# A change to a kernel

A Trainium2 kernel in raw Bass. Each change is traced through the code before it is run; then its result is given, and at the end why.

## The inputs

From the reference program:

~~~python
D_MODEL = 1024
BATCH = 1
SEQ = 1024
DEPTH = 1
DEC_BATCH = 8
DEC_SEQ = 4
PAST_LEN = 8192
PAGE_SIZE = 128
HEAD_DIM = 64
N_HEADS = 8
D_ATTN = N_HEADS * HEAD_DIM
D_CONV = D_MODEL - D_ATTN
CONV_WIDTH = 3
WINDOWS = (128, 512, 2048)
DILATIONS = (1, 4, 16)
MAX_WINDOW = max(WINDOWS)
Q_BLOCK = 128
D_IN = 3 * D_ATTN + 3 * D_CONV
D_FF = -(-8 * D_MODEL // (3 * 256)) * 256
RMS_EPS = 1e-6
ATTN_SCALE = HEAD_DIM ** -0.5
NEG_INF = -1e30
kernel_name = "hymba_longnet_shortconv_step"
_drawn_inputs = setup_inputs
def setup_inputs(seed: int = 0) -> dict:
    key = jax.random.key(seed)
    ks = jax.random.split(key, 16)
    f32 = jnp.float32
    n_buf = min(MAX_WINDOW, PAST_LEN)
    def nrm(k, shape, scale):
        return jax.random.normal(k, shape, f32) * scale
    return {
        'x_prompt': nrm(ks[0], (BATCH, SEQ, D_MODEL), 1.0),
        'x_sample': nrm(ks[1], (DEC_BATCH, DEC_SEQ, D_MODEL), 1.0),
        'state_attn_k': nrm(ks[2], (DEPTH, DEC_BATCH, n_buf, N_HEADS, HEAD_DIM), 1.0),
        'state_attn_v': nrm(ks[3], (DEPTH, DEC_BATCH, n_buf, N_HEADS, HEAD_DIM), 1.0),
        'state_conv': nrm(ks[4], (DEPTH, DEC_BATCH, CONV_WIDTH - 1, D_CONV), 1.0),
        'norm_mix_g': 1.0 + nrm(ks[5], (DEPTH, D_MODEL), 0.01),
        'w_in': nrm(ks[6], (DEPTH, D_MODEL, D_IN), D_MODEL ** -0.5),
        'w_conv': nrm(ks[7], (DEPTH, CONV_WIDTH, D_CONV), CONV_WIDTH ** -0.5),
        'w_out': nrm(ks[8], (DEPTH, D_ATTN + D_CONV, D_MODEL), (D_ATTN + D_CONV) ** -0.5),
        'norm_ffn_g': 1.0 + nrm(ks[9], (DEPTH, D_MODEL), 0.01),
        'w_gate': nrm(ks[10], (DEPTH, D_MODEL, D_FF), D_MODEL ** -0.5),
        'w_up': nrm(ks[11], (DEPTH, D_MODEL, D_FF), D_MODEL ** -0.5),
        'w_down': nrm(ks[12], (DEPTH, D_FF, D_MODEL), D_FF ** -0.5),
        'norm_final_g': 1.0 + nrm(ks[13], (D_MODEL,), 0.01),
    }
def setup_inputs(seed=0):
    import zlib
    import numpy as np
    out = dict(_drawn_inputs(seed))
    spreads = {}
    factors = {'norm_mix_g': 3.827,
     'norm_ffn_g': 39.864,
     'norm_final_g': 30.028,
     'state_attn_k': 2.942,
     'state_attn_v': 3.572}
    for name, (base, spread) in spreads.items():
        noise = np.random.default_rng([zlib.crc32(name.encode()), seed]).standard_normal(out[name].shape)
        drawn = base * np.exp(spread * noise) if base else spread * noise
        out[name] = __import__('jax').numpy.asarray(drawn.astype(out[name].dtype))
    for name, factor in factors.items():
        out[name] = (out[name] * factor).astype(out[name].dtype)
    return out
~~~

## The kernel

This version passes the check below. Parts that the changes do not touch are left out, as marked.

~~~python
from contextlib import ExitStack
import numpy as np
import concourse.bass as bass
from concourse import mybir
F32 = mybir.dt.float32
F32R = mybir.dt.float32r
I32 = mybir.dt.int32
I16 = mybir.dt.int16
ALU = mybir.AluOpType
ACT = mybir.ActivationFunctionType
AX = mybir.AxisListType
P = 128
D = 1024
KT = D // P
# ... lines 15 to 17 left out
TOK = PROMPT + SAMP
NC = 3
CH = TOK // NC
# ... lines 21 to 48 left out
def build(nc, xT, w, gains, taps, conv_state, state_k, state_v, yT, kT, v_out, conv_tail):
    with ExitStack() as ctx:
        def sb(name, shape, dt=F32):
            return ctx.enter_context(nc.sbuf_tensor(name, shape, dt))
        def sem(name):
            return ctx.enter_context(nc.semaphore(name))
# ... lines 55 to 69 left out
        out32 = sb("out32", [P, 4, CH])
# ... lines 71 to 75 left out
        g_sb = sb("g_sb", [P, 3, KT])
# ... lines 77 to 97 left out
        res = resid[:, :].rearrange("p (k t) -> p k t", k=KT)
# ... lines 99 to 102 left out
        sq6 = [sq[i // NC][:, CH * (i % NC):CH * (i % NC) + CH] for i in range(6)]
# ... lines 104 to 113 left out
        bias_h = [[work[:, 0:1024], work[:, TOK:TOK + 1024]],
                  [out32[:, :, :].rearrange("p a t -> p (a t)")[:, 0:1024], work[:, 2 * TOK:2 * TOK + 1024]]]
# ... lines 116 to 120 left out
        s_row = out32[:, :, :].rearrange("p a t -> p (a t)")[:, 0:ROW]
        o_b = resid[:, 0:512]
        stack = [resid[:, 5376:8448], late[:, 1, 4:8, :].rearrange("p k t -> p (k t)")[:, 0:3072]]
        st_q = [s[:, 0:1024] for s in stack]
        st_k = [s[:, 1024:2048] for s in stack]
        st_v = [s[:, 2048:3072].rearrange("p (k e) -> p k e", k=KT) for s in stack]
        late_p = late[:, 0, 4:8, :].rearrange("p k t -> p (k t)")
        p_turn = [[v_buf[:, b, :].rearrange("p (k t) -> p k t", k=KT) for b in range(2)],
                  [late_p[:, 2048 * b:2048 * b + 2048].rearrange("p (k t) -> p k t", k=KT) for b in range(2)]]
        recip = [[q_blk[:, t, 4 * h:4 * h + 4, :].rearrange("p b x -> p (b x)") for h in range(2)] for t in range(4)]
        o_mixed = [s_turn[:, 4 + 2 * b:6 + 2 * b, :].rearrange("p a t -> p (a t)") for b in range(2)]
        def prow(t, h):
            i = t % KT
            n = P * (i + 1)
            if i == 0:
                return out32[:, :, :].rearrange("p a t -> p (a t)")[:, 1024 + P * h:1024 + P * h + P]
            if i == 1:
                return s_turn[:, 2 * h:2 * h + 2, :].rearrange("p a t -> p (a t)")
            base, room = ((3840, 768), (0, 896), (1792, 1024))[(i - 2) % 3]
            return resid[:, base + room * h:base + room * h + n]
        ps = ctx.enter_context(nc.psum_tensor("ps", [P, 8, 512], F32))
        q_d = nc.dram_tensor("q_d", [4, P, TOK], F32).ap()
        consts_in, part_in = sem("consts_in"), sem("part_in")
        x_in = [sem(f"x_in{k}") for k in range(KT)]
        w_in = [sem(f"w_in{i}") for i in range(STAGE)]
        rows_stored = [sem(f"rows_stored{i}") for i in range(OUT_RING)]
        k_ld, v_ld = [sem("k_ld0"), sem("k_ld1")], [sem("v_ld0"), sem("v_ld1")]
        qk_in, v_in = [sem("qk_in0"), sem("qk_in1")], [sem("v_in0"), sem("v_in1")]
        x2_in = [sem(f"x2_in{k}") for k in range(KT)]
        y_out = sem("y_out")
        made = sem("made")
        w_split, part_split = sem("w_split"), sem("part_split")
        pool_chain = sem("pool_chain")
# ... lines 154 to 159 stand in the diff
        s_scored, s_turned, s_pv, s_chan = sem("s_scored"), sem("s_turned"), sem("s_pv"), sem("s_chan")
        scored, turned, pv_done = sem("scored"), sem("turned"), sem("pv_done")
        sq_done, root, hi_done = sem("sq_done"), sem("root"), sem("hi_done")
        row_copied, val_copied, h_copied, conv_hi = sem("row_copied"), sem("val_copied"), sem("h_copied"), sem("conv_hi")
        s_exped, s_copied = sem("s_exped"), sem("s_copied")
        exped, act_copied, mix_hi, v_kept = sem("exped"), sem("act_copied"), sem("mix_hi"), sem("v_kept")
        h_sq, silu_done, hid_hi = sem("h_sq"), sem("silu_done"), sem("hid_hi")
        dve_chain = sem("dve_chain")
        mean_sq, y_done, lo_done = sem("mean_sq"), sem("y_done"), sem("lo_done")
        kept, own_put = sem("kept"), sem("own_put")
        c_used, b_used, tail_done = sem("c_used"), sem("b_used"), sem("tail_done")
        s_biased, s_weighed, s_kept, s_mixed = sem("s_biased"), sem("s_weighed"), sem("s_kept"), sem("s_mixed")
        biased, rec_done = sem("biased"), sem("rec_done")
        dve_copied, mixed, mix_lo = sem("dve_copied"), sem("mixed"), sem("mix_lo")
        h_done, h_ss = sem("h_done"), sem("h_ss")
        last_cols, last_mean, last_root, last_rec, last_diag, last_spread = (
            sem(n) for n in ("last_cols", "last_mean", "last_root", "last_rec", "last_diag", "last_spread"))
        hidden, hid_lo, added = sem("hidden"), sem("hid_lo"), sem("added")
        block = ctx.enter_context(nc.Block())
        def norm_slot(i):
            return out32[:, 2 + i % 2, :]
        def cols(c):
            return slice(CH * c, CH * (c + 1))
        def fill_tiles(f):
            t, h, k0, nk = FILLS[f]
            if h == 2:
                return o_mixed[(t // 2 - 1) % 2], ps[:, 4 + f % 3, 0:256]
            return (p_turn[h][t // 2 % 2][:, k0:k0 + nk, P * (t % 2):P * (t % 2) + P],
                    ps[:, 4 + f % 3, 0:P * nk].rearrange("p (k t) -> p k t", k=nk))
        @block.sync
        def _(sp):
            def unit(u, slot=None):
                if slot is not None or u >= STAGE:
                    sp.wait_ge(w_split, 2 * (u - STAGE) + 2)
                s = u % STAGE if slot is None else slot
                sp.dma_start(w_stage[:, s, :], w[u]).then_inc(w_in[s], 16)
            sp.dma_start(g_sb[:, :, :], gains).then_inc(x_in[0], 16)
            sp.dma_start(res[:, 0, :], xT[:, 0, :]).then_inc(x_in[0], 16)
            sp.dma_start(w_stage[:, 0, 0:256], w[0][:, 0:256]).then_inc(part_in, 16)
            sp.dma_start(res[:, 1, :], xT[:, 1, :]).then_inc(x_in[1], 16)
            sp.dma_start(w_stage[:, 0, 256:1024], w[0][:, 256:1024]).then_inc(w_in[0], 16)
            for k in range(2, KT):
                sp.dma_start(res[:, k, :], xT[:, k, :]).then_inc(x_in[k], 16)
            sp.dma_start(taps_sb[:, :, :], taps).then_inc(consts_in, 16)
            sp.dma_start(cst_sb[:, :, :, :], conv_state).then_inc(consts_in, 16)
            for u in range(1, 4):
                unit(u)
            def load_keys(m):
                b, hp = divmod(m, 4)
                if m >= 2:
                    sp.wait_ge(s_scored, m - 1)
                sp.dma_start(k_ring[m % 2][:, :, SAMP * (1 - b):SAMP * (1 - b) + KEYS],
                             state_k[hp, :, 4 * b:4 * b + 4, :]).then_inc(k_ld[m % 2], 16)
            def load_values(n):
                b, i = divmod(n, KBLK)
                if n >= 2:
                    sp.wait_ge(s_pv, n - 1)
                sp.dma_start(v_ring[n % 2], state_v[i, :, 4 * b:4 * b + 4, :]).then_inc(v_ld[n % 2], 16)
            for u in range(QK_UNITS):
                for j in range(NC * u, NC * u + NC):
                    n, c = QK_ORDER[j]
                    sp.wait_ge(row_copied, j + 1)
                    sp.dma_start((q_d[n] if n < 4 else kT[n - 4])[:, cols(c)],
                                 out32[:, j % OUT_RING, :]).then_inc(rows_stored[j % OUT_RING], 16)
                for n in {5: (9, 10), 6: (11, 12), 7: (13,)}.get(u, (u + 4,)):
                    unit(n)
                if u in FIRST_KEYS_BEHIND:
                    sp.wait_ge(raw_lo, KT)
                    sp.wait_ge(sq_done, KT)
                    load_keys(FIRST_KEYS_BEHIND.index(u))
            for i in range(V_JOBS):
                j, (tt, vb) = QK_JOBS + i, divmod(i, 2)
                m = P if tt < VT - 1 else SAMP
                sp.wait_ge(val_copied, i + 1)
                sp.dma_start(v_out[tt * P:tt * P + m, 256 * vb:256 * vb + 256],
                             out32[0:m, j % OUT_RING, 0:256]).then_inc(rows_stored[j % OUT_RING], 16)
# ... lines 236 to 240 left out
            sp.wait_ge(job_done, QK_JOBS + V_JOBS)
# ... lines 242 to 264 left out
                    load_values(13)
            unit(25)
            def load_queries_keys(g):
                sp.dma_start(st_q[g % 2], q_d[g, :, 0:PROMPT]).then_inc(qk_in[g % 2], 16)
                sp.dma_start(st_k[g % 2], kT[g, :, 0:PROMPT]).then_inc(qk_in[g % 2], 16)
            def load_pair_values(g):
                sp.dma_start(st_v[g % 2], v_out[0:PROMPT, P * g:P * g + P].rearrange("(k p) n -> p k n", p=P)
                             ).then_inc(v_in[g % 2], 16)
            for s in range(OUT_RING):
                sp.wait_ge(rows_stored[s], 16 * ROWS_STORED[s])
            sp.wait_ge(s_scored, 8)
            sp.wait_ge(s_biased, 2)
            load_queries_keys(0)
            load_pair_values(0)
            unit(26)
            sp.wait_ge(job_done, IN_JOBS)
            load_queries_keys(1)
            load_pair_values(1)
            for g in (2, 3):
                unit(25 + g)
                sp.wait_ge(scored, KT * (g - 1))
                load_queries_keys(g)
                sp.wait_ge(pv_done, 4 * (g - 1))
                load_pair_values(g)
            sp.wait_ge(turned, fills_through(STEPS))
            for k in range(KT):
                sp.dma_start(res[:, k, :], xT[:, k, :]).then_inc(x2_in[k], 16)
            for u in range(OUT0 + 3 + STAGE, 37):
                unit(u)
            with sp.Fori(0, 10) as it:
                for s in range(6):
                    unit(6 * it + 37 + s, (37 + s) % STAGE)
# ... lines 297 to 303 stand in the diff
            sp.wait_ge(y_out, 16 * (NC * KT + 1))
        @block.gpsimd
        def _(pool):
            chain = Chain(pool, pool_chain)
            chain(pool.memset(ident[:, :], 0.0))
            pool.memset(ones[:, :], 1.0).then_inc(made, 1)
            chain(pool.affine_select(out=ident[:, :], in_=ident[:, :], compare_op=ALU.not_equal, fill=1.0,
                                     base=0, pattern=[[-1, P]], channel_multiplier=1))
            def split(u, slot, stage, arrived, released, hi=None, lo=None):
                pool.wait_ge(w_in[stage], arrived)
                if released is not None:
                    pool.wait_ge(job_done, released)
                    pool.tensor_tensor(gate_cell[:, 0:1], ones[:, 0:1], ones[:, 0:1], ALU.mult)
                hi, lo = (w_hi[:, slot, :], w_lo[:, slot, :]) if hi is None else (hi, lo)
                pool.tensor_copy(hi, w_stage[:, stage, :]).then_inc(w_split, 1)
                pool.wait_ge(w_split, 2 * u + 1)
                pool.tensor_tensor(lo, w_stage[:, stage, :], f32(hi), ALU.subtract).then_inc(w_split, 1)
            def straight(u):
                if QK_UNITS < u < CONV0:
                    split(u, None, u % STAGE, 16 * (u // STAGE + 1), None, v_hi[u - QK_UNITS], v_lo[u - QK_UNITS])
                    return
                if u in (FFN0 + 3, UNITS - 1):
                    split(u, None, u % STAGE, 16 * (u // STAGE + 1), None, last_hi, last_lo)
                    return
                before = FFN0 if u == FFN0 + 6 else u - 2 * RING if CONV0 <= u < CONV0 + 2 else u - RING
                if u == CONV0 + 2:
                    before = QK_UNITS
                split(u, u % RING, u % STAGE, 16 * (u // STAGE + 1), jobs_through(before) if u >= RING else None)
            pool.wait_ge(part_in, 16)
            pool.tensor_copy(w_hi[:, 0, 0:256], w_stage[:, 0, 0:256]).then_inc(part_split, 1)
            pool.wait_ge(part_split, 1)
            pool.tensor_tensor(w_lo[:, 0, 0:256], w_stage[:, 0, 0:256], f32(w_hi[:, 0, 0:256]), ALU.subtract
# ... lines 336 to 358 left out
            def spread_reciprocals(t):
# ... lines 360 to 364 left out
                for h in range(2):
                    x = 2 * (t % 4) + h
                    pool.tensor_scalar(recip[t % 4][h], ident[:, :], row_rec[:, x:x + 1], None, ALU.mult).then_inc(spread, 1)
# ... lines 368 to 381 left out
                    straight(OUT0 + 1)
                if t == 2 * KT:
                    straight(OUT0 + 2)
            for u in range(STEPS // 2 - 3, STEPS // 2):
                mixed_low(u)
            def hidden_low(it, u):
                g, half = lows_behind(u)
                if g is None:
                    return
                for i in range(NC * half, NC * half + NC):
                    f, c = divmod(i, NC)
                    pool.wait_ge(hid_hi, 12 * it + 6 * g + i + 1)
                    pool.tensor_tensor(pair_lo[:, 2 * (g % 2) + f, cols(c)], silu[:, f, cols(c)],
                                       f32(pair_hi[:, 2 * (g % 2) + f, cols(c)]), ALU.subtract).then_inc(hid_lo, 1)
            pool.wait_ge(pv_done, STEPS // 2)
            for u in range(OUT0 + 3, FFN0 + 16):
                if u == FFN0 + 1:
                    pool.wait_ge(lo_done, KT)
                straight(u)
                hidden_low(0, u)
            with pool.Fori(0, 4) as it:
                for s in range(12):
                    u = FFN0 + 16 + s
                    split(12 * it + u, u % RING, u % STAGE, 96 * it + 16 * (u // STAGE + 1),
                          72 * it + jobs_through(u - RING))
                    hidden_low(it, u)
            straight(UNITS - 2)
            hidden_low(0, UNITS - 2)
            straight(UNITS - 1)
            for j, (n, c) in enumerate(LAST_ORDER[:-2]):
                pool.wait_ge(h_sq, NC * KT + j + 1)
                if n == 0:
                    pool.tensor_copy(ssum[:, cols(c)], sq6[j % 6]).then_inc(last_ss, 1)
# ... lines 415 to 420 stand in the diff
                pe.wait_ge(w_split, 2 * u + 2)
            def three_pass(out, unit_slot, k, wcols, rhs_hi, rhs_lo, first, last):
                w = (last_hi, last_lo) if unit_slot is None else (w_hi[:, unit_slot], w_lo[:, unit_slot])
                hi, lo = w[0][:, wcols], w[1][:, wcols]
                pe.matmul(out, hi, rhs_hi, start=first, stop=False)
                pe.matmul(out, hi, rhs_lo, start=False, stop=False)
                return pe.matmul(out, lo, rhs_hi, start=False, stop=last)
            def tile_job(bank, c, slot, lows=None):
                for k in range(KT):
                    if lows is not None:
                        pe.wait_ge(lo_done, lows + k + 1)
                    mm = three_pass(ps[:, bank, 0:CH], slot, k, slice(P * k, P * k + P),
                                    act_hi[:, k, cols(c)], act_lo[:, k, cols(c)], k == 0, k == KT - 1)
                mm.then_inc(job_done, 1)
            pe.wait_ge(made, 1)
            pe.wait_ge(part_split, 2)
            for k in range(KT):
                if k == 2:
                    unit_ready(0)
                pe.wait_ge(raw_lo, k + 1)
                for c in range(NC):
                    mm = three_pass(ps[:, IN_BANK + c, 0:CH], 0, k, slice(P * k, P * k + P),
                                    act_hi[:, k, cols(c)], act_lo[:, k, cols(c)], k == 0, k == KT - 1)
                    if k == KT - 1:
                        mm.then_inc(job_done, 1)
            def first_sum(c):
                if c < 2:
                    pe.wait_ge(sq_added, KT - 1)
                else:
                    pe.wait_ge(mean_sq, 1)
                pe.matmul(ps[:, c % 2, 0:CH], ones[:, :], ssum[:, cols(c)], start=True, stop=True).then_inc(ss_done, 1)
            def column_sums():
                pe.wait_ge(mean_sq, 2)
# ... lines 454 to 587 left out
            def out_job(j):
# ... lines 589 to 597 left out
                for i, k in enumerate((4, 5, 6, 7, 0, 1, 2, 3)):
# ... lines 599 to 601 left out
                    mm = three_pass(ps[:, j % OUT_BANKS, 0:CH], (OUT0 + n) % RING, k, slice(P * k, P * k + P),
                                    hi[:, k % 4, cols(c)], lo[:, k % 4, cols(c)], i == 0, i == KT - 1)
# ... lines 604 to 612 left out
            def last_conv_part(x):
                for k in (2 * x, 2 * x + 1):
                    mm = three_pass(ps[:, conv_bank(CONV_JOBS - 1), 0:CH], (CONV_UNITS - 1) % RING, k,
                                    slice(P * k, P * k + P), act_hi[:, k, cols(NC - 1)], act_lo[:, k, cols(NC - 1)],
# ... lines 617 to 679 left out
            def last_columns(c):
                pe.wait_ge(last_ss, KT * c + KT)
                for x, o in enumerate(LAST_TILES):
                    mm = pe.matmul(ps[:, c, x:x + 1], ssum[:, CH * c + o:CH * c + o + P], ones[:, 0:1],
                                   start=True, stop=True)
                mm.then_inc(last_cols, 1)
            def keep_busy(times):
                pe.wait_ge(y_done, NC * KT + KT)
                for _ in range(times):
                    pe.matmul(ps[:, 0, 0:P], ones[:, :], ones[:, :], start=True, stop=True)
            def final_columns():
# ... lines 691 to 693 left out
                for x, o in enumerate(LAST_TILES):
                    pe.matmul(ps[:, 2 + x, 0:1], ssum[:, CH * c + o:CH * c + o + P], ones[:, 0:1], start=True, stop=False)
# ... lines 696 to 704 left out
            def last_rows(c, bank):
                pe.wait_ge(last_diag, 3 * c + 3)
                for x, o in enumerate(LAST_TILES):
                    mm = pe.matmul(ps[:, bank, o:o + P], ones[:, :], s_turn[:, (3 * c + x) % 8, :], start=True, stop=True)
                mm.then_inc(last_spread, 1)
            def sum_of_squares(c):
# ... lines 711 to 714 left out
                pe.matmul(ps[:, bank, 0:CH], ones[:, :], ssum[:, cols(c)], start=True, stop=True).then_inc(ss_all, 1)
# ... lines 716 to 735 left out
                        elif it == 0 and g == 1:
                            pe.wait_ge(hidden, FIRST_GATES.index((n, c)) + 1)
                        else:
                            pe.wait_ge(hidden, 12 * it + 6 * (g - 1) + 3 * n + c + 1)
                        tile_job(3 * (n % 2) + c, c, u % RING)
            def down(it, g, last=False):
                u0 = UNITS - 2 if last else FFN0 + 6 * (g + 1) + 2
                unit_ready(u0 + 1 if last else 12 * it + u0 + 1)
                pe.wait_ge(hid_lo, 12 * it + 6 * g + 6)
                if not last:
                    pe.wait_ge(hidden, 12 * it + 6 * (g + 1) + 1)
                for i in range(NC * KT):
                    n, c = LAST_ORDER[i] if last else divmod(i, NC)
                    if last and i >= LAST_RING:
                        pe.wait_ge(h_done, NC * KT + i - LAST_RING + 1)
                    elif last and last_bank(i) == 6:
                        pe.wait_ge(added, NC * KT * (GROUPS - 1))
                    elif not last and i >= 2:
                        pe.wait_ge(added, 48 * it + 24 * g + i - 1)
                    for f in range(2):
                        hi, lo = (last_hi, last_lo) if last and f else (w_hi[:, (u0 + f) % RING], w_lo[:, (u0 + f) % RING])
                        hi, lo = hi[:, P * n:P * n + P], lo[:, P * n:P * n + P]
                        out = ps[:, last_bank(i) if last else 6 + i % 2, 0:CH]
                        x_hi, x_lo = (t[:, 2 * (g % 2) + f, cols(c)] for t in (pair_hi, pair_lo))
                        pe.matmul(out, hi, x_hi, start=(f == 0), stop=False)
                        pe.matmul(out, hi, x_lo, start=False, stop=False)
                        mm = pe.matmul(out, lo, x_hi, start=False, stop=(f == 1))
                    mm.then_inc(job_done, 1)
                    if last and i in LAST_COLUMNS_BEHIND:
                        last_columns(LAST_COLUMNS_BEHIND.index(i))
                    if last and i in LAST_ROWS_BEHIND:
                        c = LAST_ROWS_BEHIND.index(i)
                        last_rows(c, c)
                if last:
                    final_columns()
                    last_rows(2, 2)
            gate_up(0, 0, first=True)
            for it in range(5):
                for g in (1, 2):
                    gate_up(it, g)
                    down(it, g - 1)
            down(5, 0, last=True)
        @block.scalar
        def _(act):
            def copy(out, in_):
                return act.activation(out, in_, ACT.Copy)
            def take_root(which, c):
                act.wait_ge(mean_sq, NC * which + c + 1)
                r = rstd if which else r_in
                act.activation(r[:, cols(c)], r[:, cols(c)], ACT.Sqrt).then_inc(root, 1)
            def normal_hi(c, ks=range(KT)):
                for k in ks:
                    i = KT * c + k
                    act.wait_ge(y_done, i + 1)
                    copy(act_hi[:, k, cols(c)], norm_slot(i)).then_inc(hi_done, 1)
            def raw_high(k):
                act.wait_ge(x_in[k], 16 if k else 32)
                act.activation(act_hi[:, k, :], res[:, k, :], ACT.Copy, scale=g_sb[:, 0, k:k + 1]).then_inc(raw_hi, 1)
            def raw_square(k):
                if k >= 3:
                    act.wait_ge(sq_added, k - 2)
                act.activation(sq[k % 2] if k else ssum, res[:, k, :], ACT.Square).then_inc(sq_done, 1)
            for k in range(KT):
                raw_high(k)
            raw_square(0)
            act.wait_ge(w_in[1], 16)
            act.wait_ge(w_split, 2)
            copy(w_hi[:, 1, :], w_stage[:, 1, :]).then_inc(w_split, 1)
            for k in range(1, KT):
                raw_square(k)
            for c in range(NC):
                take_root(0, c)
# ... lines 808 to 810 left out
            for j in range(QK_JOBS, QK_JOBS + V_JOBS):
# ... lines 812 to 820 left out
                if tt == VT - 1:
                    act.activation(v_s[:, 256 * vb:256 * vb + 256], src, ACT.Copy, scale=r).then_inc(v_kept, 1)
                act.activation(out32[0:m, j % OUT_RING, 0:256], src, ACT.Copy, scale=r).then_inc(val_copied, 1)
            def sample_exp(b):
                act.wait_ge(s_biased, b + 1)
                act.activation(s_row, s_row, ACT.Exp, scale=-1.0, bias=s_neg[:, b:b + 1],
# ... lines 827 to 844 left out
            def exponential(t, h):
                x = 2 * (t % 4) + h
                act.wait_ge(biased, 2 * t + h + 1)
                act.activation(prow(t, h), prow(t, h), ACT.Exp, scale=-1.0, bias=row_neg[:, x:x + 1],
# ... lines 849 to 879 left out
            def square(which, j):
# ... lines 881 to 889 left out
                act.activation(sq6[j % 6] if which else ps[:, OUT_BANKS, 0:CH], res[:, n, cols(c)], ACT.Square
                               ).then_inc(h_sq, 1)
            def first_silu():
                for i, (f, c) in enumerate(FIRST_GATES):
                    act.wait_ge(job_done, OUT_JOB0 + 24 + FIRST_JOBS.index((f, c)) + 1)
                    yield act.activation(silu[:, f, cols(c)], ps[:, 3 * f + c, 0:CH], ACT.Silu).then_inc(silu_done, 1)
# ... lines 896 to 918 left out
            def gates(it, g, first=False):
                job = 72 * it + FFN_JOB0 + 36 * g
                if first:
                    for _ in first_silus:
                        pass
                for i in range(0 if first else 6):
                    f, c = divmod(i, NC)
                    act.wait_ge(job_done, job + i + 1)
                    act.wait_ge(hid_lo, 12 * it + 6 * (g - 1) + i + 1)
                    act.activation(silu[:, f, cols(c)], ps[:, 3 * f + c, 0:CH], ACT.Silu).then_inc(silu_done, 1)
                for i in range(6):
                    f, c = divmod(i, NC)
                    act.wait_ge(hidden, FIRST_GATES.index((f, c)) + 1 if first else 12 * it + 6 * g + i + 1)
                    if not first:
                        act.wait_ge(job_done, job)
                    copy(pair_hi[:, 2 * (g % 2) + f, cols(c)], silu[:, f, cols(c)]).then_inc(hid_hi, 1)
            def last_roots(c):
                act.wait_ge(last_mean, c + 1)
                act.activation(r_last[:, 3 * c:3 * c + 3], r_last[:, 3 * c:3 * c + 3], ACT.Sqrt).then_inc(last_root, 1)
            def last_diagonals(c):
                act.wait_ge(last_rec, c + 1)
                for x in range(3 if c < NC - 1 else 2):
                    act.activation(s_turn[:, (3 * c + x) % 8, :], ident[:, :], ACT.Copy,
                                   scale=r_last[:, 3 * c + x:3 * c + x + 1]).then_inc(last_diag, 1)
            gates(0, 0, first=True)
            with act.Fori(0, 5) as it:
                for g in (1, 2):
                    gates(it, g)
            act.activation(r_last[:, 3 * NC - 1:3 * NC], ones[:, 0:1], ACT.Sqrt)
            for j in range(NC * KT):
                square(1, j)
                if j in LAST_COLUMNS_BEHIND:
                    last_roots(LAST_COLUMNS_BEHIND.index(j))
                if j - 1 in LAST_COLUMNS_BEHIND:
# ... lines 953 to 958 stand in the diff
            def count_steps(out, age, age_n, n_i, a, b, scale):
                yield chain(dve.tensor_scalar(n_i, age_n, 3, None, ALU.bitwise_and))
                yield chain(dve.tensor_scalar(b, n_i, 0.0, None, ALU.is_equal))
                yield chain(dve.scalar_tensor_tensor(a, age, 512.0, b, ALU.is_le, ALU.mult))
                yield chain(dve.scalar_tensor_tensor(a, age, 128.0, a, ALU.is_le, ALU.add))
                yield chain(dve.tensor_scalar(n_i, age_n, 15, None, ALU.bitwise_and))
                yield chain(dve.tensor_scalar(b, n_i, 0.0, None, ALU.is_equal))
                yield chain(dve.scalar_tensor_tensor(b, age, 2048.0, b, ALU.is_le, ALU.mult))
                yield chain(dve.tensor_tensor(a, a, b, ALU.add))
                yield chain(dve.scalar_tensor_tensor(a, age, 0.0, a, ALU.is_ge, ALU.mult))
                yield chain(dve.tensor_scalar(b, a, 0.0, MASKED * scale, ALU.is_equal, ALU.mult))
                yield chain(dve.tensor_scalar(out, a, 2.0, LN2 * scale, ALU.is_equal, ALU.mult))
                yield chain(dve.tensor_tensor(out, out, b, ALU.add))
                yield chain(dve.tensor_scalar(b, a, 3.0, LN3 * scale, ALU.is_equal, ALU.mult))
                yield chain(dve.tensor_tensor(out, out, b, ALU.add))
            def row_constants():
                chain(dve.tensor_scalar(row_i[:, 1:2], row_i[:, 0:1], 3, None, ALU.arith_shift_right))
                chain(dve.tensor_scalar(row_i[:, 2:3], row_i[:, 1:2], 3, None, ALU.bitwise_and))
                chain(dve.tensor_scalar(row_i[:, 3:4], row_i[:, 0:1], 7, None, ALU.bitwise_and))
                chain(dve.tensor_copy(row_f[:, 1:4], row_i[:, 1:4]))
                chain(dve.tensor_scalar(slope_i[:, :], row_f[:, 3:4], -2.0 ** 23, 129 * 2.0 ** 23, ALU.mult, ALU.add))
                chain(dve.tensor_scalar(slope_n[:, :], slope_i[:, :].bitcast(F32), -1.0, None, ALU.mult))
                chain(dve.tensor_scalar(head_mask[:, :, :], head_i, row_f[:, 3:4], None, ALU.is_equal))
                chain(dve.tensor_scalar(sel_t[:, :], col_i[:, :], row_f[:, 1:2], None, ALU.is_equal))
            def key_steps():
                token, turn = row_f[:, 1:2], row_f[:, 2:3]
                own = key_age.rearrange("p (n k) -> p n k", k=SAMP)[:, 0:30:29, :]
                ok = key_a.rearrange("p (n k) -> p n k", k=SAMP)[:, 0:30:29, :]
                yield chain(dve.tensor_scalar(key_age[:, SAMP:SAMP + KEYS], key_i[:, :], turn, None, ALU.add))
                yield chain(dve.tensor_scalar(own, own_i[:, :, :], token, None, ALU.add))
                yield chain(dve.tensor_scalar(ok, own, turn, None, ALU.is_le))
                yield chain(dve.scalar_tensor_tensor(own, own, 1.0, ok, ALU.add, ALU.mult))
# ... lines 991 to 993 left out
                yield chain(dve.scalar_tensor_tensor(key_bias, key_age, slope_n[:, 0:1], key_bias, ALU.mult, ALU.add))
# ... lines 995 to 998 left out
            def mean_square(which, c):
# ... lines 1000 to 1004 left out
                dve.tensor_scalar((rstd if which else r_in)[:, cols(c)], ps[:, bank, 0:CH], 1.0 / D, EPS, ALU.mult, ALU.add).then_inc(mean_sq, 1)
            def inverse_root(c):
                dve.wait_ge(root, NC + c + 1)
                chain(dve.reciprocal(rstd[:, cols(c)], rstd[:, cols(c)]))
            def normals(c, ks):
                def low(i):
                    k = i % KT
                    dve.wait_ge(hi_done, i + 1)
                    dve.tensor_tensor(act_lo[:, k, cols(c)], norm_slot(i), f32(act_hi[:, k, cols(c)]),
                                      ALU.subtract).then_inc(lo_done, 1)
                for k in ks:
# ... lines 1016 to 1018 left out
                    dve.scalar_tensor_tensor(norm_slot(i), res[:, k, cols(c)], g_sb[:, 1, k:k + 1], rstd[:, cols(c)],
                                             ALU.mult, ALU.mult).then_inc(y_done, 1)
# ... lines 1021 to 1024 left out
            def raw_low(k):
                dve.wait_ge(raw_hi, k + 1)
                dve.scalar_tensor_tensor(act_lo[:, k, :], res[:, k, :], g_sb[:, 0, k:k + 1], f32(act_hi[:, k, :]),
                                         ALU.mult, ALU.subtract).then_inc(raw_lo, 1)
# ... lines 1029 to 1033 left out
            def first_rstd(c):
                dve.wait_ge(root, c + 1)
                chain(dve.reciprocal(r_in[:, cols(c)], r_in[:, cols(c)]))
            def column_rstd():
                dve.wait_ge(col_root, 1)
                dve.reciprocal(r_col[:, :], r_col[:, :]).then_inc(col_rec, 1)
                chain(dve.tensor_tensor(r_in2, r_in, r_in, ALU.mult))
# ... lines 1041 to 1056 left out
            def row_out(j):
# ... lines 1058 to 1060 left out
                dve.tensor_tensor(out32[:, j % OUT_RING, :], ps[:, IN_BANK + j % 6, 0:CH], r_in[:, cols(QK_ORDER[j][1])],
                                  ALU.mult).then_inc(row_copied, 1)
# ... lines 1063 to 1065 left out
            dve.tensor_scalar(r_col[:, 0:VT - 1], ps[:, 1, 0:VT - 1], 1.0 / D, EPS, ALU.mult, ALU.add)
            dve.tensor_scalar(r_col[0:SAMP, VT - 1:VT], ps[0:SAMP, 1, VT - 1:VT], 1.0 / D, EPS, ALU.mult, ALU.add
# ... lines 1068 to 1077 left out
            for j in range(QK_JOBS + V_JOBS):
# ... lines 1079 to 1084 left out
                src = out32[:, j % OUT_RING, :]
                if j < QK_JOBS and QK_ORDER[j][1] == NC - 1:
# ... lines 1087 to 1089 left out
                    if n < 4:
                        for hh in range(2):
                            r = slice(HD * hh, HD * hh + HD)
                            dve.tensor_copy(q_blk[r, n, :, :].rearrange("p b (t h) -> p b t h", t=NT)[:, :, :, 2 * n + hh],
                                            src[r, CH - SAMP:CH].rearrange("p (b t) -> p b t", b=NB)).then_inc(kept, 1)
                    else:
                        dve.tensor_copy(k_s[:, n - 4, :], src[:, CH - SAMP:CH]).then_inc(kept, 1)
# ... lines 1097 to 1118 left out
            def sample_weighed(b):
# ... lines 1120 to 1122 left out
                dve.scalar_tensor_tensor(o_b, ps[:, 2, :], s_rec[:, b:b + 1],
                                         head_mask[:, :, :].rearrange("p h d -> p (h d)"), ALU.mult,
                                         ALU.mult).then_inc(s_weighed, 1)
# ... lines 1126 to 1129 left out
            def conv_gated(p):
                for c in range(NC):
                    cj = 9 * p + c
                    dve.wait_ge(job_done, QK_JOBS + V_JOBS + cj + 1)
                    dve.tensor_tensor(h_c[:, cols(c)], ps[:, conv_bank(cj), 0:CH], r_in2[:, cols(c)],
                                      ALU.mult).then_inc(h_copied, 1)
                for c in range(NC):
# ... lines 1137 to 1139 left out
                    gate = ps[:, conv_bank(cj), 0:CH]
                    if c < NC - 1:
                        dve.tensor_tensor(u_c[:, 2 + CH * c:2 + CH * c + CH], gate, h_c[:, cols(c)],
                                          ALU.mult).then_inc(c_used, 1)
                    else:
                        n = CH - SAMP
                        chain(dve.tensor_tensor(u_c[:, 2 + CH * c:2 + PROMPT], gate[:, 0:n], h_c[:, CH * c:PROMPT], ALU.mult))
                        dve.tensor_tensor(u_s[:, :, 2:6], gate[:, n:CH].rearrange("p (b t) -> p b t", b=NB),
                                          h_c[:, PROMPT:].rearrange("p (b t) -> p b t", b=NB),
                                          ALU.mult).then_inc(c_used, 1)
                chain(dve.tensor_copy(u_s[:, :, 0:2], cst_sb[:, p, :, :]))
                dve.wait_ge(c_used, NC * p + NC)
            def conv_taps(p):
# ... lines 1153 to 1155 left out
                for k in range(3):
                    w_k = taps_sb[:, p, k:k + 1]
                    for acc, u in ((acc_c[:, 0:PROMPT], u_c[:, k:k + PROMPT]), (acc_s, u_s[:, :, k:k + NT])):
                        if k == 0:
                            chain(dve.tensor_scalar(acc, u, w_k, None, ALU.mult))
                        else:
                            chain(dve.scalar_tensor_tensor(acc, u, w_k, acc, ALU.mult, ALU.add))
                chain(dve.tensor_tensor(acc_c, acc_c, r_in, ALU.mult))
# ... lines 1164 to 1166 left out
            def conv_out(p, c):
                cj = 9 * p + 2 * NC + c
                dve.wait_ge(job_done, QK_JOBS + V_JOBS + cj + 1)
                dve.tensor_tensor(acc_c[:, cols(c)], ps[:, conv_bank(cj), 0:CH], acc_c[:, cols(c)],
                                  ALU.mult).then_inc(b_used, 1)
            def head_bias(g, h):
                chain(dve.scalar_tensor_tensor(bias_h[h][g % 2], age_i[:, :], -8.0 * SLOPE[2 * g + h], count8,
                                               ALU.mult, ALU.add))
# ... lines 1175 to 1193 left out
            def mixed_out(u):
                dve.wait_ge(pv_done, u + 1)
                dve.wait_ge(act_copied, copies(rec_fill(u))[1])
                dve.tensor_tensor(o_mixed[u % 2], ps[:, 7, 0:256], o_mixed[u % 2], ALU.mult).then_inc(mixed, 1)
# ... lines 1198 to 1262 left out
            def add_product(which, j):
# ... lines 1264 to 1268 left out
                dve.tensor_tensor(res[:, n, cols(c)], ps[:, bank, 0:CH], res[:, n, cols(c)],
                                  ALU.add).then_inc(h_done, 1)
            def add_squares(j):
                n, c = OUT_ORDER[j]
                dve.wait_ge(h_sq, j + 1)
                if n == 0:
                    dve.tensor_copy(ssum[:, cols(c)], ps[:, OUT_BANKS, 0:CH]).then_inc(h_ss, 1)
                else:
                    dve.wait_ge(h_ss, OUT_ORDER.index((n - 1, c)) + 1)
                    dve.tensor_tensor(ssum[:, cols(c)], ps[:, OUT_BANKS, 0:CH], ssum[:, cols(c)], ALU.add).then_inc(h_ss, 1)
# ... lines 1279 to 1305 left out
            def hidden_of(it, g, first=False):
                for i in range(6):
# ... lines 1308 to 1311 left out
                    dve.tensor_tensor(silu[:, f, cols(c)], ps[:, 3 * f + c, 0:CH], silu[:, f, cols(c)],
                                      ALU.mult).then_inc(hidden, 1)
            hidden_of(0, 0, first=True)
            with dve.Fori(0, 5) as it:
                for g in (1, 2):
                    hidden_of(it, g)
                    for i in range(NC * KT):
                        n, c = divmod(i, NC)
                        dve.wait_ge(job_done, 72 * it + FFN_JOB0 + 36 * g + 12 + i + 1)
                        dve.tensor_tensor(res[:, n, cols(c)], ps[:, 6 + i % 2, 0:CH], res[:, n, cols(c)],
                                          ALU.add).then_inc(added, 1)
            def last_means(c):
                dve.wait_ge(last_cols, c + 1)
                sums = ps[:, c, 0:3] if c < NC - 1 else ps[:, 2:5, 0]
                dve.tensor_scalar(r_last[:, 3 * c:3 * c + 3], sums, 1.0 / D, EPS, ALU.mult, ALU.add
                                  ).then_inc(last_mean, 1)
            def last_reciprocals(c):
                dve.wait_ge(last_root, c + 1)
                dve.reciprocal(r_last[:, 3 * c:3 * c + 3], r_last[:, 3 * c:3 * c + 3]).then_inc(last_rec, 1)
                if c == NC - 1:
                    dve.wait_ge(last_rec, c + 1)
                    dve.tensor_scalar(s_turn[:, (3 * c + 2) % 8, :], ident[:, :], r_last[:, 3 * c + 2:3 * c + 3], None,
                                      ALU.mult).then_inc(last_diag, 1)
            def last_normals(c, ks):
                dve.wait_ge(last_spread, c + 1)
                for k in ks:
                    dve.scalar_tensor_tensor(res[:, k, cols(c)], res[:, k, cols(c)], g_sb[:, 2, k:k + 1],
                                             ps[:, c, 0:CH], ALU.mult, ALU.mult).then_inc(y_done, 1)
            for j in range(NC * KT):
                add_product(1, j)
                for c in range(2):
                    if j == LAST_COLUMNS_BEHIND[c]:
                        last_means(c)
                    if j == LAST_COLUMNS_BEHIND[c] + 1:
                        last_reciprocals(c)
                if LAST_ROWS_BEHIND[0] <= j < LAST_ROWS_BEHIND[0] + KT:
                    last_normals(0, [j - LAST_ROWS_BEHIND[0]])
                if j == LAST_ROWS_BEHIND[1] + 1:
                    last_normals(1, [0])
            last_normals(1, range(1, 4))
            last_means(2)
# ... lines 1353 to 1359 stand in the diff
    def __call__(self, ins):
        ins.then_inc(self.sem, 1)
        self.n += 1
        self.eng.wait_ge(self.sem, self.base + self.n)
    def loop(self, it, per, turns):
        self.base, self.per, self.turns = it * per, per, turns
        return self.n
    def end(self, start):
        assert self.n - start == self.per, (self.n - start, self.per)
        self.base, self.n = 0, start + self.per * self.turns
QK_ORDER = [(n, c) for n in range(QK_UNITS) for c in range(NC)]
OUT_ORDER = [(n, c) for c in range(NC) for n in (0, 1)] + [(n, c) for n in range(2, OUT_UNITS - 3) for c in range(NC)] + [
    (n, c) for c in range(NC) for n in range(OUT_UNITS - 3, OUT_UNITS)]
LAST_ORDER = [(n, c) for c in range(NC) for n in range(KT)]
FIRST_GATES = [(f, c) for c in range(NC) for f in range(2)]
FIRST_JOBS = [(n, c) for c in range(NC) for n in range(4)]
H_ORDERS = [OUT_ORDER, LAST_ORDER]
CONV_RING = 5
OUT_RING = 4
IN_BANK = 2
STEPS = 4 * KT
FIRST_KEYS_BEHIND = [1, 2]
SCORES_BEHIND = [0, 1, 4, 7]
LATE_SCORES_BEHIND = [4, 4, 9, 12]
VALUES_BEHIND = [3, 5, 7, 9, 10, 11, 13]
LATE_VALUES_BEHIND = [19, 20, 21, 22, 23, 25, 26]
OUT_JOB0 = IN_JOBS
FFN_JOB0 = OUT_JOB0 + 24 + 12 - 36
LAST_JOB0 = OUT_JOB0 + 24 + 12 + 36 * (GROUPS - 1)
BIAS_BEHIND = [6, 7, 11, 12, 19, 20]
OUT_BANKS = 5
SUMS_BEHIND = [18, 22]
LAST_COLUMNS_BEHIND = [10, 18]
# ... lines 1393 to 1398 stand in the diff
    return max(j for j, (n, cc) in enumerate(OUT_ORDER) if cc == c) + 1
def jobs_through(u):
    if u < QK_UNITS:
        return QK_ORDER.index((u, NC - 1)) + 1
    if u < CONV0:
        return QK_JOBS + V_JOBS
    if u < OUT0:
        return QK_JOBS + V_JOBS + NC * (u - CONV0 + 1)
    if u < FFN0:
        return IN_JOBS + OUT_ORDER.index((u - OUT0, NC - 1)) + 1
    if u < FFN0 + 4:
        return IN_JOBS + len(OUT_ORDER) + FIRST_JOBS.index((u - FFN0, NC - 1)) + 1
    g, s = divmod(u - FFN0 - 4, 6)
    base = OUT_JOB0 + 24 + 12 + 36 * g
    return base + (NC * (s + 1) if s < 4 else 36)
def lows_behind(u):
    if u in (FFN0 + 5, FFN0 + 6):
        return 0, u - FFN0 - 5
    g, s = divmod(u - FFN0 - 3, 6)
    return (g, s) if g >= 1 and s < 2 else (None, None)
def conv_bank(cj):
    return {CONV_JOBS - 2: 3, CONV_JOBS - 1: 7}.get(cj, 3 + cj % CONV_RING)
def conv_before(cj):
    return max(b for b in range(-CONV_RING, cj) if conv_bank(b) == conv_bank(cj))
def kept_through(j):
    return sum((2 if n < 4 else 1) for n, c in QK_ORDER[:j + 1] if c == NC - 1)
ROWS_STORED = [len(range(s, QK_JOBS + V_JOBS, OUT_RING)) for s in range(OUT_RING)]
def fills():
    out = []
    for t in range(STEPS):
        i = t % KT
        out += [(t, h, 0, min(i + 1, 4)) for h in range(2)]
# ... lines 1431 to 1509 left out
~~~

## The check

Each version is built for the chip and then run in the instruction-level simulator with its race detector on. The run must end, and the outputs must be finite and agree with the reference within bounds. A version can fail by a data race, a semaphore race, a deadlock, NaN or inf, wrong values, a read of memory that it has not written, or a refusal by the build. The simulator fills memory that was never written with NaN and refuses most reads of bytes that still belong to an earlier tile. The race detector takes semaphore waits and drains, with what follows from them, as order. Queue order serves between TensorE's matmuls and transposes, except in the row-tile case below; on another engine it does not order a compute instruction's write after an earlier compute instruction's read, whatever the distance. It also counts as data races, when nothing orders them, two engines on one PSUM bank and 32-partition quadrant, reads included; two matmuls from different row tiles of one tiling mode into one bank and quadrant; and two Pool instructions in which different Q7 cores both read or both write the same 16 partitions, the cores being counted from each operand's start partition. A wait on an engine's compute instruction covers its earlier compute instructions. Most reads of SBUF or PSUM bytes last written under another tensor's name are refused, padding included.

## Change 1, to the kernel above

~~~diff
--- before.py
+++ after.py
@@ -154,6 +154,7 @@
         raw_hi, raw_lo, sq_added = sem("raw_hi"), sem("raw_lo"), sem("sq_added")
         cols_summed, col_mean, col_root, col_rec = (sem(n) for n in ("cols_summed", "col_mean", "col_root", "col_rec"))
         spread, last_ss = sem("spread"), sem("last_ss")
+        gain_spread, pool_y = sem("gain_spread"), sem("pool_y")
         conv_lo, q_zeroed = sem("conv_lo"), sem("q_zeroed")
         ss_done, ss_all = sem("ss_done"), sem("ss_all")
         job_done = sem("job_done")
@@ -297,7 +298,10 @@
             unit(97)
             for i in range(NC * KT):
                 c, k = divmod(i, KT)
-                sp.wait_ge(y_done, NC * KT + i + 1)
+                if i < NC * KT - POOL_LAST:
+                    sp.wait_ge(y_done, NC * KT + i + 1)
+                else:
+                    sp.wait_ge(pool_y, i - (NC * KT - POOL_LAST) + 1)
                 sp.dma_start(yT[:, k, cols(c)], res[:, k, cols(c)]).then_inc(y_out, 16)
             sp.wait_ge(tail_done, 4)
             sp.dma_start(conv_tail, tail_sb[:, :, :]).then_inc(y_out, 16)
@@ -415,6 +419,11 @@
                 else:
                     pool.wait_ge(last_ss, j)
                     pool.tensor_tensor(ssum[:, cols(c)], ssum[:, cols(c)], sq6[j % 6], ALU.add).then_inc(last_ss, 1)
+            for x in range(POOL_LAST):
+                k = KT - POOL_LAST + x
+                pool.wait_ge(gain_spread, x + 1)
+                pool.tensor_tensor(res[:, k, cols(NC - 1)], res[:, k, cols(NC - 1)], out32[:, x, :], ALU.mult
+                                   ).then_inc(pool_y, 1)
         @block.tensor
         def _(pe):
             def unit_ready(u):
@@ -953,6 +962,11 @@
                     last_diagonals(LAST_COLUMNS_BEHIND.index(j - 1))
             last_roots(2)
             last_diagonals(2)
+            act.wait_ge(last_spread, NC)
+            for x in range(POOL_LAST):
+                k = KT - POOL_LAST + x
+                act.activation(out32[:, x, :], ps[:, NC - 1, 0:CH], ACT.Copy, scale=g_sb[:, 2, k:k + 1]
+                               ).then_inc(gain_spread, 1)
         @block.vector
         def _(dve):
             chain = Chain(dve, dve_chain)
@@ -1353,7 +1367,7 @@
             last_normals(1, range(4, 5))
             last_reciprocals(2)
             last_normals(1, range(5, 8))
-            last_normals(2, range(KT))
+            last_normals(2, range(KT - POOL_LAST))
 class Chain:
     def __init__(self, eng, sem):
         self.eng, self.sem, self.base, self.n = eng, sem, 0, 0
@@ -1393,6 +1407,7 @@
 LAST_ROWS_BEHIND = [13, 21]
 LAST_TILES = [0, P, CH - P]
 LAST_RING = 5
+POOL_LAST = 2
 def last_bank(i):
     return 3 + i % LAST_RING
 def chunk_end(c):
~~~

### Trace

1. Hunks in order.
   - Two semaphores are added: `gain_spread` and `pool_y`.
   - The sync output loop waits on `pool_y` instead of `y_done` for its last `POOL_LAST` stores of `res`.
   - The gpsimd queue gets two multiplies: `res[:, k, cols(2)]` times `out32[:, x, :]`, in place.
   - The scalar queue gets a wait on `last_spread` and two activations from `ps[:, NC - 1, 0:CH]` into `out32[:, x, :]`, scaled by `g_sb[:, 2, k:k + 1]`.
   - `last_normals(2, range(KT))` becomes `range(KT - POOL_LAST)`.
   - `POOL_LAST = 2` is added at module level.

2. Names and counts. `POOL_LAST` is a module constant, read only when `build` runs, so it is defined in time. The two semaphores keep the printed list under the 256 on the core, of which some are reserved. No SBUF tensor is added, so no space sum is needed.

3. Sync loop. `NC * KT` is 24, so i = 0..21 wait for `y_done` at 25..46, and i = 22, 23 wait for `pool_y` at 1 and 2.
   - The first trip has c = 0, k = 0 and waits for 25.
   - i = 15 is c = 1, k = 7 and waits for 40.
   - i = 21 is c = 2, k = 5 and waits for 46.
   - The vector engine increments `y_done` in the tail 8 + 8 + 6 = 22 times. With the 24 from the earlier normals that makes 46.
   - i = 22 is k = 6, which matches x = 0 on the Pool side (`k = KT - POOL_LAST + x` = 6). i = 23 is k = 7 with x = 1.
   The stores and their producers line up. `keep_busy` waits for 32, which is still reached.

4. Can the new waits close a cycle?
   - `last_rows(2, 2)` waits for `last_diag` at 9. Chunks 0 and 1 give 6 from the scalar engine, chunk 2 gives 2 from it, and `last_reciprocals(2)` gives 1 on the vector engine, so 9 is reached.
   - The new `act.wait_ge(last_spread, NC)` stands after `last_diagonals(2)`, so the scalar engine has already supplied its 8.
   - The PE then raises `last_spread` to 3, the scalar engine raises `gain_spread` to 1 and 2, and Pool raises `pool_y`. Nothing upstream waits on these.
   No deadlock follows.

5. Semaphore ownership. `gain_spread` is incremented only by the scalar engine and `pool_y` only by Pool, each in queue order. `last_spread` is incremented only by the PE. Each new wait is met by one fixed set of increments, so no semaphore race appears.

6. Arithmetic. The old form was res × g × spread, with spread in `ps[:, 2]`. The new form is (spread × g) on the scalar engine, then res × that on Pool. An activation with Copy computes func(scale × in), and the scale is a [P, 1] operand of `g_sb` with the same k. The values differ only by fp32 rounding, which closes the wrong-value question.

7. Operand legality. The scalar engine may read PSUM in fp32 and write SBUF. Pool touches only `res` and `out32`, both SBUF, so the rule that GpSimd cannot touch PSUM holds. Shapes are [128, CH] on all sides. `out32[:, 0, :]` and `out32[:, 1, :]` are written by the activation under the name `out32` before Pool reads them, and `gain_spread` orders that.

8. Is `out32` slot 0 or 1 still in use by something else? `norm_slot` uses slots 2 and 3. The row stores are drained by the `rows_stored` waits on sync. `s_row`, `prow` at i == 0 and `bias_h` belong to the sampling and attention phases. The FFN and the last product, waited for by `last_spread` at 3, come far behind these. The `sq6` pieces lie in `sq`, whose definition is left out, so whether `sq` overlaps `out32` is not visible. Even if it did, the last sums are behind `last_ss` or the final columns, but this cannot be settled here.

9. `res` on Pool. Tiles k = 6, 7 of chunk 2 were last written by `add_product(1, 22)` and `(1, 23)` on the vector engine and read by the scalar squares. The squares precede the new activations on the scalar queue, and `gain_spread` on a later instruction of that engine covers them. The squares wait on the additions through lines left out; the sums of squares need them. The vector engine now touches only k = 0..5 of chunk 2, so its writes are disjoint from Pool's.

10. PSUM bank 2. Which engines use it once `last_spread` is 3?
    - The scalar engine: `act.wait_ge(last_spread, NC)`, then `act.activation(out32[:, x, :], ps[:, NC - 1, 0:CH], ...)`. `NC - 1` is 2, so this is bank 2, all 128 partitions, twice.
    - The vector engine: `last_normals(2, range(6))` does `dve.wait_ge(last_spread, c + 1)` with c = 2, also value 3. Six `scalar_tensor_tensor` reads of `ps[:, c, 0:CH]` follow, also bank 2 and all four quadrants.
    Does anything order the two groups? The scalar activations wait on no `y_done`. `last_normals(2, ...)` waits on no `gain_spread`. The vector work before it, `last_reciprocals(2)` and `last_normals(1, range(5, 8))`, lies upstream or reads bank 1 and orders nothing after the spread. Both groups are released by the same PE increment.

11. Does a read against a read count? In the Trainium skill's PSUM page, two engines on one bank and quadrant raise PSUM_COLLISION even for ScalarE read with VectorE read, and colliding reads can return wrong data. The check likewise counts reads. In the old code only the vector engine read bank 2 at this point, so the conflict is new.

12. Weighing. Waits, counts, legality and arithmetic close. The unordered pair on bank 2 stands on every schedule, because no semaphore path joins the scalar reads with the vector reads in either direction. It is first met at the activation for x = 0 against the vector read for k = 0 of chunk 2. The possible overlap in `sq` is unseen and ranks below. The forecast is a data race in the form of a PSUM bank conflict.

Verdict before the run: it fails with a data race (chance of passing: 4 in 100).

### Result

The version failed with a data race.

~~~text
PsumBankConflict: PSUM bank conflict (core 0): Activation READ(ps) and the earlier DVE READ(ps) both use PSUM bank 2, partitions 0-31, and nothing orders them: the earlier instruction is DVE instruction #884 and engine Activation is only synchronized with DVE instructions through #875.
Prior Instruction I-12460 : DVE TensorScalarPtr out=[dt.float32@resid_set+5984:[[8448, 128], [1, 352]]] in=[dt.float32@resid_set+5984:[[8448, 128], [1, 352]], dt.float32@g_sb_set+21:[[24, 128], [1, 1]], dt.float32@ps_set+1024:[[4096, 128], [1, 352]]] op0=AluOpType.mult reverse0=False op1=AluOpType.mult reverse1=False apply_transpose=False is_tensor_scalar_addr=False is_scalar_tensor_tensor=True is_tensor_tensor_scan=False negate_second_output=False  update:S[y_done]++1
Current Instruction I-10963 : ACT Activation wait:S[last_spread]>=3 out=[dt.float32@out32_set:[[1408, 128], [1, 352]]] in=[dt.float32@ps_set+1024:[[4096, 128], [1, 352]], 0, dt.float32@g_sb_set+22:[[24, 128], [1, 1]], 0] func=ActivationFunctionType.Copy  update:S[gain_spread]++1
~~~

## Trying a fix

Step 10 found this: `ps_set+1024` is bank 2. `g_sb_set+22` marks the activation for k = 6; `g_sb_set+21` marks DVE #884 as the last vector read, k = 5. Making the vector group wait for both activations orders the pair and keeps Pool's share alongside.

~~~diff
--- before.py
+++ after.py
@@ -1368,4 +1368,5 @@
             last_reciprocals(2)
             last_normals(1, range(5, 8))
+            dve.wait_ge(gain_spread, POOL_LAST)
             last_normals(2, range(KT - POOL_LAST))
 class Chain:
~~~

Both scalar reads of bank 2 raise `gain_spread` to 2 before any of the six vector reads starts. The activations need only `last_spread` at 3, whose vector inputs come earlier in that queue, so no cycle closes. `y_done` still ends at 46. The remaining risk is an earlier user of `out32` slots 0 and 1 or of `res`, hidden in left-out lines and likely already ordered. Chance of passing: 91 in 100.

The patched version passed the check.

The run confirms that the wait on `gain_spread` clears the conflict and closes no cycle; it was not run on a chip. This cures the fault: on a shared bank, the activations and vector normals must take turns. It gives up their overlap, while Pool's multiplies may still run beside the six normals. The left-out users of `out32` and `res`, guessed as likely ordered, raised nothing.

## Why change 1 failed

The deciding rule is in the check and in the Trainium skill's PSUM page: two engines on one bank and quadrant conflict, reads included. Before the change the vector engine was the row's sole reader, and its wait on `last_spread` ordered it after the PE's write. That wait orders each reader after the write, but not two readers against each other. On a chip an overlap raises PSUM_COLLISION and can return wrong data (not run), so harm is real.

The trace in hindsight. Steps 10 and 11 decided it. Step 12 is off in "first met at the activation for x = 0 against the vector read for k = 0 of chunk 2". That pair is unordered too and the activation is right, but the vector read that the message names is that of k = 5. The other numbers recount correctly: waits 25 to 46, 22 tail increments, `last_diag` 9.

Step 8 rested on the left-out definition of `sq`, and step 9 on left-out waits in `square`. The patched version still writes the same `out32` slots and still multiplies `res` on Pool, and it passes, so those doubts are settled for the check.

To carry over. When work is split so that a second engine reads a PSUM bank and quadrant that another engine already reads, at whatever columns, check whether waits or drains order the two reads; if nothing does, add that order or give each reader its own bank or quadrant.
